# Hybrid encoder block: attention, bidirectional gated recurrence and gated feed-forward network

A Trainium2 kernel in Tile, and a series of changes to it. Each change is traced through the code, then its result is given.

The kernel normalizes 1024 tokens and 16 meta tokens, projects them to queries, keys, values and recurrent branches, runs bidirectional scans and attention, then applies an output projection and a gated feed-forward network, each with a residual add. FP32 operands of the projections are split by `split` into a high and a low float32r part, and `mm3` accumulates three products in PSUM. Most large SBUF tiles, such as `X`, `xp`, `wgrp` and `rope`, share the tag `pg` with `N_PAGES = 15` slots, while most weight loads pass through three `raw` buffers. The pool `p1a` serves the norm, key/value and query stage beside the pools `pages`, `rawp`, `kv`, `const` and `small`. Tile derives waits from the reads and writes of each tile and hands a slot on once all accesses to its tile are done.

## The inputs

The reference program's inputs, by name, type and shape:

~~~text
x: float32 [1, 1024, 1024]
meta_tokens: float32 [16, 1024]
norm1_g: float32 [1, 1024]
w_in: float32 [1, 1024, 5632]
conv_w: float32 [1, 4, 1024]
conv_b: float32 [1, 1024]
rg_wa: float32 [1, 2, 8, 128, 128]
rg_ba: float32 [1, 2, 1024]
rg_wx: float32 [1, 2, 8, 128, 128]
rg_bx: float32 [1, 2, 1024]
rg_lambda: float32 [1, 2, 1024]
q_norm_g: float32 [1, 128]
k_norm_g: float32 [1, 128]
w_out: float32 [1, 1024, 1024]
norm2_g: float32 [1, 1024]
w_ffn_in: float32 [1, 1024, 5632]
w_ffn_out: float32 [1, 2816, 1024]
~~~

## The kernel

This version passes the check below.

~~~python
import math
from contextlib import ExitStack
import concourse.bass as bass
import concourse.tile as tile
from concourse import mybir
from concourse._compat import with_exitstack
F32 = mybir.dt.float32
F32R = mybir.dt.float32r
F16 = mybir.dt.float16
BF16 = mybir.dt.bfloat16
AF = mybir.ActivationFunctionType
ALU = mybir.AluOpType
AX = mybir.AxisListType
ENG = mybir.EngineType
PSUM = bass.MemoryType.PSUM
D = 1024
T = 1024
NM = 16
NK = T + NM
HD = 128
NH = 8
NKV = 2
NB = 8
DFF = 2816
NF = DFF // 128
EPS = 1e-6
C0 = NM + 512
PG = 4 * C0
KPAD = 1152
COL_Q, COL_K, COL_XR, COL_GR, COL_GA, COL_GM = 0, 1024, 1536, 2560, 3584, 4608
N_PAGES = 15
@with_exitstack
def tile_hybrid_encoder_block(
    ctx: ExitStack,
    tc: tile.TileContext,
    x: bass.AP,
    meta_tokens: bass.AP,
    norm1_g: bass.AP,
    w_in: bass.AP,
    conv_w: bass.AP,
    conv_b: bass.AP,
    rg_wa: bass.AP,
    rg_ba: bass.AP,
    rg_wx: bass.AP,
    rg_bx: bass.AP,
    rg_lambda: bass.AP,
    q_norm_g: bass.AP,
    k_norm_g: bass.AP,
    w_out: bass.AP,
    norm2_g: bass.AP,
    w_ffn_in: bass.AP,
    w_ffn_out: bass.AP,
    ident_in: bass.AP,
    cos_in: bass.AP,
    sin_in: bass.AP,
    out: bass.AP,
):
    nc = tc.nc
    V, S, G, PE, SP = nc.vector, nc.scalar, nc.gpsimd, nc.tensor, nc.sync
    x = x[0]
    out = out[0]
    w_in = w_in[0]
    w_out = w_out[0]
    w_ffn_in = w_ffn_in[0]
    w_ffn_out = w_ffn_out[0]
    dram = ctx.enter_context(tc.tile_pool(name="dram", bufs=1, space=bass.MemoryType.DRAM))
    const = ctx.enter_context(tc.tile_pool(name="const", bufs=1))
    pages = ctx.enter_context(tc.tile_pool(name="pages", bufs=N_PAGES))
    small = ctx.enter_context(tc.tile_pool(name="small", bufs=4))
    rawp = ctx.enter_context(tc.tile_pool(name="rawp", bufs=3))
    def page(shape, dtype, name):
        return pages.tile(shape, dtype, tag="pg", name=name)
    def raw_tile(shape):
        return rawp.tile(shape, F32, tag="raw", name="raw")
    def f32(ap):
        return ap.bitcast(F32)
    def split(src, hi, lo):
        S.activation(out=hi, in_=src, func=AF.Copy)
        V.tensor_tensor(out=lo, in0=src, in1=f32(hi), op=ALU.subtract)
    def mm3(ps, terms):
        n = len(terms)
        for k, (lh, ll, rh, rl) in enumerate(terms):
            PE.matmul(out=ps, lhsT=lh, rhs=rh, start=(k == 0), stop=False)
            PE.matmul(out=ps, lhsT=lh, rhs=rl, start=False, stop=False)
            PE.matmul(out=ps, lhsT=ll, rhs=rh, start=False, stop=(k == n - 1))
    ident = const.tile([128, 128], F32, name="ident")
    SP.dma_start(out=ident, in_=ident_in)
    q_d = [dram.tile([2, HD, T], F32, name=f"q_d{h}") for h in range(NH)]
    rm_d = [dram.tile([128, T], F32, name=f"rm_d{b}") for b in range(NB)]
    mix_d = [dram.tile([128, T], F32, name=f"mix_d{h}") for h in range(NH - 1)]
    def rstd(sq_sum, n, count, scale=1.0):
        k = sq_sum.shape[1]
        v, sd, r, e = (small.tile([128, 4], F32, name=nm)[:n, :k] for nm in ("rv", "sd", "r", "re"))
        V.tensor_scalar(out=v, in0=sq_sum, scalar1=1.0 / count, scalar2=EPS, op0=ALU.mult, op1=ALU.add)
        S.activation(out=sd, in_=v, func=AF.Sqrt)
        V.reciprocal(out=r, in_=sd)
        V.tensor_tensor(out=e, in0=r, in1=r, op=ALU.mult)
        V.tensor_tensor(out=e, in0=e, in1=v, op=ALU.mult)
        V.tensor_scalar(out=e, in0=e, scalar1=-0.5 * scale, scalar2=1.5 * scale, op0=ALU.mult, op1=ALU.add)
        V.tensor_tensor(out=r, in0=r, in1=e, op=ALU.mult)
        return r
    def norm_rows(rows, n, gain, y):
        ss = small.tile([128, 1], F32, name="ss")
        S.activation(out=y, in_=rows, func=AF.Square, accum_out=ss[:n])
        r = rstd(ss[:n], n, D)
        V.scalar_tensor_tensor(out=y, in0=rows, scalar=r, in1=gain[:n], op0=ALU.mult, op1=ALU.mult)
    def real(c):
        return NM if c == 0 else 0
    kv_pool = tc.tile_pool(name="kv", bufs=1)
    kvp = kv_pool.__enter__()
    kT = kvp.tile([128, 2, NKV, NK], F32R, name="kT")
    vt = kvp.tile([128, 9, 2, NKV * HD], F16, name="vt")
    undo = kvp.tile([128, 1], F32, name="undo")
    X = [[[None, None], [None, None]], [[None, None], [None, None]]]
    for hl in range(2):
        for kh in range(2):
            X[hl][kh][0] = page([128, 4, C0], F32R, f"xn{hl}{kh}0")
            X[hl][kh][1] = page([128, 4, 512], F32R, f"xn{hl}{kh}1")
    def xs(hl, kk, c, a, b):
        return X[hl][kk // 4][c][:, kk % 4, a:b]
    psp = tc.tile_pool(name="ps1", bufs=1, space=PSUM)
    ps1 = psp.__enter__()
    def psA(name):
        return ps1.tile([128, 2, 512], F32, tag="A", bufs=3, name=name)
    def psB(name):
        return ps1.tile([128, 512], F32, tag="B", bufs=2, name=name)
    p1a_pool = tc.tile_pool(name="p1a", bufs=2)
    pa = p1a_pool.__enter__()
    g1b = pa.tile([128, D], F32, bufs=1, name="g1b")
    qgb = pa.tile([128, HD], F32, bufs=1, name="qgb")
    kgb = pa.tile([128, HD], F32, bufs=1, name="kgb")
    rope = page([128, 2, 8, HD], F32, "rope")
    cosT, sinT = rope[:, 0], rope[:, 1]
    vm = pa.tile([128, NKV * HD], F32, bufs=1, name="vm")
    xt = {}
    slots = []
    def load_x(t):
        if not slots:
            p = page([128, 2, D], F32, "xp")
            slots.extend([p[:, 0], p[:, 1]])
        d = slots.pop(0)
        if t == "m":
            xt[t] = d[:NM]
            SP.dma_start(out=xt[t], in_=meta_tokens)
        else:
            xt[t] = d
            SP.dma_start(out=d, in_=x[128 * t:128 * t + 128])
    def load_group(col):
        gp = []
        for j in range(4):
            raw = raw_tile([128, 2, 512])
            SP.dma_start(out=raw, in_=w_in[256 * j:256 * j + 256, col:col + 512].rearrange("(k p) c -> p k c", p=128))
            w = page([128, 2, 2, 512], F32R, "wgrp")
            split(raw, w[:, :, 0], w[:, :, 1])
            gp.append(w)
        return gp
    def emit_norm(t):
        n, c, o = (NM, 0, 0) if t == "m" else (128, t // 4, real(t // 4) + 128 * (t % 4))
        rows = xt.pop(t)
        y = pa.tile([128, D], F32, name="y")
        norm_rows(rows, n, g1b, y[:n])
        ps = psA("xT")
        for kk in range(8):
            PE.transpose(out=ps[:, kk // 4, n * (kk % 4):n * (kk % 4) + n], in_=y[:n, 128 * kk:128 * kk + 128], identity=ident[:n, :n])
        for kh in range(2):
            src = ps[:, kh, 0:4 * n].rearrange("p (k t) -> p k t", k=4)
            split(src, X[0][kh][c][:, :, o:o + n], X[1][kh][c][:, :, o:o + n])
    def nat_project(ps, w, c, o):
        mm3(ps, [(xs(0, kk, c, o, o + 128), xs(1, kk, c, o, o + 128), w[kk // 2][:, kk % 2, 0], w[kk // 2][:, kk % 2, 1]) for kk in range(8)])
    def swap_terms(dst, src, sn, nh):
        s4 = src.rearrange("p h (a f i) -> p h a f i", a=2, f=2)
        d4 = dst.rearrange("p h (a f i) -> p h a f i", a=2, f=2)
        n4 = sn.rearrange("p (a f i) -> p a f i", a=2, f=2)
        for f in range(2):
            V.tensor_tensor(
                out=d4[:, :, :, f], in0=s4[:, :, :, 1 - f],
                in1=n4[:, :, f].unsqueeze(1).to_broadcast([128, nh, 2, 32]), op=ALU.mult,
            )
    def head_norm_rope(ps, n, nh, gain, t, scale):
        src = ps.rearrange("p (h d) -> p h d", h=nh)
        sq = pa.tile([128, 4, HD], F32, tag="sq", bufs=2, name="sq")
        S.activation(out=sq[:n, :nh], in_=src, func=AF.Square)
        ss = small.tile([128, 4], F32, name="hs")
        V.tensor_reduce(out=ss[:n, :nh], in_=sq[:n, :nh], axis=AX.X, op=ALU.add)
        r = rstd(ss[:n, :nh], n, HD, scale)
        qn = pa.tile([128, 4, HD], F32, name="qn")
        for h in range(nh):
            V.scalar_tensor_tensor(out=qn[:n, h], in0=src[:, h], scalar=r[:, h:h + 1], in1=gain[:n], op0=ALU.mult, op1=ALU.mult)
        if t == "m":
            return qn
        qs = pa.tile([128, 4, HD], F32, tag="sq", bufs=2, name="qs")
        swap_terms(qs[:, :nh], qn[:, :nh], sinT[:, t], nh)
        V.tensor_tensor(out=qn[:, :nh], in0=qn[:, :nh], in1=cosT[:, t].unsqueeze(1).to_broadcast([128, nh, HD]), op=ALU.mult)
        V.tensor_tensor(out=qn[:, :nh], in0=qn[:, :nh], in1=qs[:, :nh], op=ALU.add)
        return qn
    def emit_kv(t, w):
        c, o, n = (0, 0, NM) if t == "m" else (t // 4, real(t // 4) + 128 * (t % 4), 128)
        ps = psB("kvps")
        nat_project(ps, w, c, o)
        if t == "m":
            S.activation(out=vm[:NM], in_=ps[:NM, 256:512], func=AF.Copy)
        else:
            S.activation(out=vf[:, t], in_=ps[:, 256:512], func=AF.Copy)
        return head_norm_rope(ps[:n, 0:256], n, NKV, kgb, t, 1.0)
    def emit_kT(t, kn):
        n, o = (NM, T) if t == "m" else (128, 128 * t)
        ps = psA("kTps")
        for h in range(NKV):
            PE.transpose(out=ps[:, 0, n * h:n * h + n], in_=kn[:n, h], identity=ident[:n, :n])
        split(ps[:, 0, 0:NKV * n].rearrange("p (h t) -> p h t", h=NKV), kT[:, 0, :, o:o + n], kT[:, 1, :, o:o + n])
    def emit_q(t, w):
        ps = psB("qps")
        nat_project(ps, w, t // 4, real(t // 4) + 128 * (t % 4))
        return head_norm_rope(ps, 128, 4, qgb, t, HD ** -0.5)
    def emit_qT(t, g, qn):
        ps = psA("qTps")
        for h in range(4):
            PE.transpose(out=ps[:, 0, 128 * h:128 * h + 128], in_=qn[:, h], identity=ident)
        st = pa.tile([128, 2, 4, 128], F32R, name="qst")
        split(ps[:, 0].rearrange("p (h t) -> p h t", h=4), st[:, 0], st[:, 1])
        for h in range(4):
            SP.dma_start(out=q_d[4 * g + h][:, :, 128 * t:128 * t + 128].rearrange("l d t -> d l t"), in_=f32(st[:, :, h]))
    load_x(0)
    SP.dma_start(out=g1b, in_=norm1_g.to_broadcast([128, D]))
    wkv = load_group(COL_K)
    load_x("m")
    load_x(1)
    SP.dma_start(out=kgb, in_=k_norm_g.to_broadcast([128, HD]))
    SP.dma_start(out=cosT, in_=cos_in)
    SP.dma_start(out=sinT, in_=sin_in)
    SP.dma_start(out=qgb, in_=q_norm_g.to_broadcast([128, HD]))
    vf = pa.tile([128, 8, NKV * HD], F32, bufs=1, name="vf")
    emit_norm(0)
    emit_norm("m")
    emit_norm(1)
    prev = None
    for t in range(8):
        if t + 2 < 8:
            load_x(t + 2)
            emit_norm(t + 2)
        cur = emit_kv(t, wkv)
        if prev is not None:
            emit_kT(*prev)
        prev = (t, cur)
    cur = emit_kv("m", wkv)
    emit_kT(*prev)
    prev = ("m", cur)
    rows = pa.tile([88, 128], F32, bufs=1, name="rows")
    SP.dma_start(out=rows[0:16], in_=rg_ba[0].rearrange("r (b c) -> (r b) c", c=128))
    SP.dma_start(out=rows[16:32], in_=rg_bx[0].rearrange("r (b c) -> (r b) c", c=128))
    SP.dma_start(out=rows[32:48], in_=rg_lambda[0].rearrange("r (b c) -> (r b) c", c=128))
    SP.dma_start(out=rows[48:80], in_=conv_w[0].rearrange("j (b c) -> (j b) c", c=128))
    SP.dma_start(out=rows[80:88], in_=conv_b.rearrange("o (b c) -> (o b) c", c=128))
    cst = const.tile([128, 88], F32, name="cst")
    cL = const.tile([128, 16], F32, name="cL")
    ncL = const.tile([128, 16], F32, name="ncL")
    def emit_consts():
        ps = psB("cps")
        PE.transpose(out=ps[:, 0:88], in_=rows, identity=ident[:88, :88])
        V.tensor_copy(out=cst, in_=ps[:, 0:88])
        lam = cst[:, 32:48]
        ng = const.tile([128, 16], F32, name="ng")
        z = const.tile([128, 16], F32, name="z")
        w = const.tile([128, 16], F32, name="lw")
        w2 = const.tile([128, 16], F32, name="lw2")
        acc = const.tile([128, 16], F32, name="lacc")
        V.tensor_scalar(out=ng, in0=lam, scalar1=-1.0, scalar2=None, op0=ALU.mult)
        V.tensor_tensor(out=z, in0=lam, in1=ng, op=ALU.min)
        S.activation(out=z, in_=z, func=AF.Exp)
        V.tensor_scalar(out=w, in0=z, scalar1=2.0, scalar2=None, op0=ALU.add)
        V.reciprocal(out=w, in_=w)
        V.tensor_tensor(out=w, in0=w, in1=z, op=ALU.mult)
        V.tensor_tensor(out=w2, in0=w, in1=w, op=ALU.mult)
        V.tensor_scalar(out=acc, in0=w2, scalar1=1.0 / 17, scalar2=1.0 / 15, op0=ALU.mult, op1=ALU.add)
        for k in (13, 11, 9, 7, 5, 3, 1):
            V.tensor_tensor(out=acc, in0=acc, in1=w2, op=ALU.mult)
            V.tensor_scalar(out=acc, in0=acc, scalar1=1.0 / k, scalar2=None, op0=ALU.add)
        V.tensor_tensor(out=acc, in0=acc, in1=w, op=ALU.mult)
        V.tensor_scalar(out=ng, in0=ng, scalar1=0.0, scalar2=None, op0=ALU.max)
        V.scalar_tensor_tensor(out=acc, in0=acc, scalar=2.0, in1=ng, op0=ALU.mult, op1=ALU.add)
        V.tensor_scalar(out=cL, in0=acc, scalar1=8.0, scalar2=None, op0=ALU.mult)
        V.tensor_scalar(out=ncL, in0=acc, scalar1=-8.0, scalar2=None, op0=ALU.mult)
    def emit_v():
        mx = small.tile([128, 2], F32, bufs=1, name="mx")
        V.memset(mx, 0.0)
        V.tensor_reduce(out=mx[:, 0:1], in_=vf, axis=AX.XY, op=ALU.max, apply_absolute_value=True)
        V.tensor_reduce(out=mx[:NM, 1:2], in_=vm[:NM], axis=AX.X, op=ALU.max, apply_absolute_value=True)
        m1 = small.tile([128, 1], F32, bufs=1, name="m1")
        V.tensor_tensor(out=m1, in0=mx[:, 0:1], in1=mx[:, 1:2], op=ALU.max)
        ma = small.tile([128, 1], F32, bufs=1, name="ma")
        G.partition_all_reduce(ma, m1, 128, bass.bass_isa.ReduceOp.absmax)
        V.tensor_scalar(out=ma, in0=ma, scalar1=1e-30, scalar2=None, op0=ALU.max)
        V.tensor_scalar(out=undo, in0=ma, scalar1=2.0 ** -28, scalar2=None, op0=ALU.mult)
        V.tensor_scalar(out=m1, in0=ma, scalar1=2.0 ** -14, scalar2=None, op0=ALU.mult)
        vsc = small.tile([128, 1], F32, bufs=1, name="vsc")
        V.reciprocal(out=vsc, in_=m1)
        V.memset(vt[:, 8], 0.0)
        for dst, src, n in ((vt[:, 0:8], vf, 128), (vt[:NM, 8:9], vm[:NM].unsqueeze(1), NM)):
            S.activation(out=dst[:, :, 0], in_=src, func=AF.Copy, scale=vsc[:n])
            V.scalar_tensor_tensor(out=dst[:, :, 1], in0=src, scalar=vsc[:n], in1=dst[:, :, 0], op0=ALU.mult, op1=ALU.subtract)
    for g in range(2):
        wq = load_group(COL_Q + 512 * g)
        for t in range(8):
            cur = emit_q(t, wq)
            if len(prev) == 2:
                emit_kT(*prev)
            else:
                emit_qT(*prev)
            prev = (t, g, cur)
        if g == 0:
            emit_v()
    emit_consts()
    emit_qT(*prev)
    p1a_pool.__exit__(None, None, None)
    p1b_pool = tc.tile_pool(name="p1b", bufs=1, reuse_waits="tile")
    pb = p1b_pool.__enter__()
    def load_block(col):
        raw = raw_tile([128, 8, 128])
        SP.dma_start(out=raw, in_=w_in[:, col:col + 128].rearrange("(k p) c -> p k c", p=128))
        w = page([128, 2, 8, 128], F32R, "wblk")
        split(raw, w[:, 0], w[:, 1])
        return w
    def feat_project(ps, w, c, a, b):
        mm3(ps, [(w[:, 0, kk], w[:, 1, kk], xs(0, kk, c, a, b), xs(1, kk, c, a, b)) for kk in range(8)])
    def project_real(ps, w):
        feat_project(ps[:, 0], w, 0, NM, C0)
        feat_project(ps[:, 1], w, 1, 0, 512)
    H0 = C0 // 2
    def load_gates(b):
        raw = pb.tile([128, 2, 2, 128], F32, name="graw")
        SP.dma_start(out=raw[:, :, 0], in_=rg_wa[0][:, b].rearrange("r c d -> c r d"))
        SP.dma_start(out=raw[:, :, 1], in_=rg_wx[0][:, b].rearrange("r c d -> c r d"))
        w = pb.tile([128, 2, 2, 2, 128], F32R, name="gw")
        split(raw, w[:, 0], w[:, 1])
        return w
    def halves(ap):
        return ap[:, 0:C0].rearrange("p (j t) -> p j t", j=2)
    def xr_project(b, w):
        pA, pB = psA("xrA"), psB("xrB")
        feat_project(pA[:, 0, 0:H0], w, 0, 0, H0)
        feat_project(pA[:, 1, 0:H0], w, 0, H0, C0)
        feat_project(pB, w, 1, 0, 512)
        xp = pb.tile([128, NK + 3], F32, name="xrp")
        G.memset(xp[:, 0:2], 0.0)
        G.memset(xp[:, NK + 2:NK + 3], 0.0)
        S.activation(out=halves(xp[:, 2:]), in_=pA[:, :, 0:H0], func=AF.Copy)
        S.activation(out=xp[:, 2 + C0:2 + NK], in_=pB, func=AF.Copy)
        xc = pb.tile([128, NK], F32, bufs=2, name="xc")
        S.activation(out=xc, in_=xp[:, 0:NK], func=AF.Identity, scale=cst[:, 48 + b:49 + b], bias=cst[:, 80 + b:81 + b])
        for j in range(1, 4):
            V.scalar_tensor_tensor(
                out=xc, in0=xp[:, j:j + NK], scalar=cst[:, 48 + 8 * j + b:49 + 8 * j + b], in1=xc, op0=ALU.mult, op1=ALU.add,
            )
        xh = pb.tile([128, 2, NK], F32R, name="xch")
        split(xc, xh[:, 0], xh[:, 1])
        return xc, xh
    def gm_project(b, w):
        pm = psA("gmA")
        project_real(pm, w)
        sg = pb.tile([128, T], F32, name="sg")
        S.activation(out=sg, in_=pm.rearrange("p j t -> p (j t)"), func=AF.Sigmoid)
        return sg
    def gr_project(b, w, sg):
        ps = psA("grA")
        project_real(ps, w)
        flat = ps.rearrange("p j t -> p (j t)")
        tg = pb.tile([128, T], F32, name="tg")
        S.activation(out=tg, in_=flat, func=AF.Square)
        V.tensor_scalar(out=tg, in0=tg, scalar1=0.044715, scalar2=1.0, op0=ALU.mult, op1=ALU.add)
        V.tensor_tensor(out=tg, in0=tg, in1=flat, op=ALU.mult)
        S.activation(out=tg, in_=tg, func=AF.Tanh, scale=math.sqrt(2.0 / math.pi))
        V.scalar_tensor_tensor(out=tg, in0=tg, scalar=1.0, in1=flat, op0=ALU.add, op1=ALU.mult)
        V.scalar_tensor_tensor(out=tg, in0=tg, scalar=0.5, in1=sg, op0=ALU.mult, op1=ALU.mult)
        return tg
    def gates(b, gw, xh):
        ri = []
        for r in range(2):
            p = page([128, 2, NK], F32, "ri")
            ri.append(p)
            for kind in range(2):
                wh, wl = gw[:, 0, r, kind], gw[:, 1, r, kind]
                bias = cst[:, 16 * kind + 8 * r + b:16 * kind + 8 * r + b + 1]
                def gate(ps, a, e):
                    mm3(ps, [(wh, wl, xh[:, 0, a:e], xh[:, 1, a:e])])
                pA = psA("gA")
                if r == 0:
                    pB = psB("gB")
                    gate(pA[:, 0, 0:H0], 0, H0)
                    gate(pA[:, 1, 0:H0], H0, C0)
                    gate(pB, C0, NK)
                    S.activation(out=halves(p[:, kind]), in_=pA[:, :, 0:H0], func=AF.Sigmoid, bias=bias)
                    S.activation(out=p[:, kind, C0:NK], in_=pB, func=AF.Sigmoid, bias=bias)
                else:
                    gate(pA[:, 0], NM, C0)
                    gate(pA[:, 1], C0, NK)
                    S.activation(out=p[:, kind, NM:NK], in_=pA.rearrange("p j t -> p (j t)"), func=AF.Sigmoid, bias=bias)
        return ri
    def decays(b, ri, xc):
        aa = []
        for r in range(2):
            p = ri[r]
            lo = 0 if r == 0 else NM
            q = page([128, 2, NK], F32, "aa")
            aa.append(q)
            rr, ii = p[:, 0, lo:NK], p[:, 1, lo:NK]
            a1, a2 = q[:, 0, lo:NK], q[:, 1, lo:NK]
            cc = slice(8 * r + b, 8 * r + b + 1)
            S.activation(out=a1, in_=rr, func=AF.Exp, scale=ncL[:, cc])
            S.activation(out=a2, in_=a1, func=AF.Square)
            S.activation(out=rr, in_=rr, func=AF.Tanh, scale=cL[:, cc])
            V.scalar_tensor_tensor(out=rr, in0=a2, scalar=1.0, in1=rr, op0=ALU.add, op1=ALU.mult)
            V.tensor_tensor(out=ii, in0=ii, in1=xc[:, lo:NK], op=ALU.mult)
        return aa
    def scans(b, ri, aa, tg):
        for r in range(2):
            rr = ri[r][:, 0, (0 if r == 0 else NM):NK]
            S.activation(out=rr, in_=rr, func=AF.Sqrt)
        for r in range(2):
            p, q = ri[r], aa[r]
            lo = 0 if r == 0 else NM
            rr, ii, a1 = p[:, 0, lo:NK], p[:, 1, lo:NK], q[:, 0, lo:NK]
            V.tensor_tensor(out=ii, in0=ii, in1=rr, op=ALU.mult)
            if r:
                rr, ii, a1 = rr[:, ::-1], ii[:, ::-1], a1[:, ::-1]
            V.tensor_tensor_scan(out=rr, data0=a1, data1=ii, initial=0.0, op0=ALU.mult, op1=ALU.add)
        hf, hb = ri[0][:, 0, NM:NK], ri[1][:, 0, NM:NK]
        V.tensor_tensor(out=hf, in0=hf, in1=hb, op=ALU.add)
        V.tensor_tensor(out=hf, in0=hf, in1=tg, op=ALU.mult)
        SP.dma_start(out=rm_d[b], in_=hf)
    w_xr = load_block(COL_XR)
    w_gm = load_block(COL_GM)
    gw = load_gates(0)
    conv = xr_project(0, w_xr)
    for b in range(NB):
        w_gr = load_block(COL_GR + 128 * b)
        sg = gm_project(b, w_gm)
        ri = gates(b, gw, conv[1])
        if b + 1 < NB:
            w_xr = load_block(COL_XR + 128 * (b + 1))
            gw = load_gates(b + 1)
        tg = gr_project(b, w_gr, sg)
        aa = decays(b, ri, conv[0])
        if b + 1 < NB:
            w_gm = load_block(COL_GM + 128 * (b + 1))
            conv = xr_project(b + 1, w_xr)
        else:
            wga = load_block(COL_GA)
        scans(b, ri, aa, tg)
    def load_head(h):
        q = page([128, 2, T], F32R, "qh")
        G.dma_start(out=q, in_=q_d[h].rearrange("l d t -> d l t"))
        return q
    ga0 = page([128, 2, T], F32, "gar")
    ps = psA("ga0")
    project_real(ps, wga)
    S.activation(out=ga0[:, 0], in_=ps.rearrange("p j t -> p (j t)"), func=AF.Copy)
    SP.dma_start(out=ga0[:, 1], in_=rm_d[0])
    p1b_pool.__exit__(None, None, None)
    psp.__exit__(None, None, None)
    p2_pool = tc.tile_pool(name="p2", bufs=2, reuse_waits="tile")
    p2 = p2_pool.__enter__()
    psp = tc.tile_pool(name="ps2", bufs=1, space=PSUM, reuse_waits="tile")
    ps2 = psp.__enter__()
    SB = [ps2.tile([128, 3, 512], F32, name=f"S{i}") for i in range(2)]
    KC = 348
    for s in SB:
        V.memset(s[:, 2, NK - 2 * KC:KC], -1e30)
    PP = [p2.tile([128, 2, KPAD], F16, bufs=1, name=f"PP{i}") for i in range(3)]
    for p in PP:
        G.memset(p[:, :, NK:KPAD], 0.0)
    n_tile = [0]
    PT = {}
    def emit_scores(h, i, q):
        kv = h // 4
        n = n_tile[0]
        n_tile[0] += 1
        s = SB[n % 2]
        pair = PP[n % 3]
        for j in range(3):
            a, e = KC * j, min(KC * j + KC, NK)
            qs = slice(128 * i, 128 * i + 128)
            mm3(s[:, j, 0:e - a], [(q[:, 0, qs], q[:, 1, qs], kT[:, 0, kv, a:e], kT[:, 1, kv, a:e])])
        nm = small.tile([128, 1], F32, name="nm")
        V.tensor_reduce(out=nm, in_=s[:, :, 0:KC], axis=AX.XY, op=ALU.max, negate=True)
        p = p2.tile([128, 3, KC], F32, name="p")
        den = small.tile([128, 1], F32, name="den")
        S.activation(out=p, in_=s[:, :, 0:KC], func=AF.Exp, bias=nm, accum_out=den)
        r = small.tile([128, 1], F32, name="pr")
        V.tensor_scalar(out=den, in0=den, scalar1=2.0 ** -14, scalar2=None, op0=ALU.mult)
        V.reciprocal(out=r, in_=den)
        pf = p.rearrange("p j k -> p (j k)")[:, 0:NK]
        S.activation(out=pair[:, 0, 0:NK], in_=pf, func=AF.Copy, scale=r)
        V.scalar_tensor_tensor(out=pair[:, 1, 0:NK], in0=pf, scalar=r, in1=pair[:, 0, 0:NK], op0=ALU.mult, op1=ALU.subtract)
        if i % 2 == 0:
            PT[h, i // 2] = p2.tile([128, 18, 256], F16, name="PT")
        SP.dma_start_transpose(
            out=PT[h, i // 2][:, :, 128 * (i % 2):128 * (i % 2) + 128], in_=pair.rearrange("p l k -> p (l k)"),
        )
    def emit_pv(h, u, gar):
        kv = h // 4
        pt = PT.pop((h, u))
        ps = ps2.tile([128, 256], F32, name="pv")
        vs = slice(HD * kv, HD * kv + HD)
        terms = [(j, 0, j) for j in range(9)] + [(j, 0, 9 + j) for j in range(9)] + [(j, 1, j) for j in range(9)]
        for n, (j, hl, m) in enumerate(terms):
            PE.matmul(out=ps, lhsT=vt[:, j, hl, vs], rhs=pt[:, m], start=(n == 0), stop=(n == len(terms) - 1))
        c = slice(256 * u, 256 * u + 256)
        V.scalar_tensor_tensor(out=gar[:, 0, c], in0=ps, scalar=undo, in1=gar[:, 0, c], op0=ALU.mult, op1=ALU.mult)
        V.tensor_tensor(out=gar[:, 1, c], in0=gar[:, 1, c], in1=gar[:, 0, c], op=ALU.add)
        if h < NH - 1:
            SP.dma_start(out=mix_d[h][:, c], in_=gar[:, 1, c])
    def ga_steps(h):
        w = load_block(COL_GA + 128 * h)
        gar = page([128, 2, T], F32, "gar")
        SP.dma_start(out=gar[:, 1], in_=rm_d[h])
        def steps():
            for c in range(2):
                ps = ps2.tile([128, 512], F32, name="gap")
                a = real(c)
                for k4 in range(4):
                    for kk in (2 * k4, 2 * k4 + 1):
                        lh, ll, rh, rl = w[:, 0, kk], w[:, 1, kk], xs(0, kk, c, a, a + 512), xs(1, kk, c, a, a + 512)
                        PE.matmul(out=ps, lhsT=lh, rhs=rh, start=(kk == 0), stop=False)
                        PE.matmul(out=ps, lhsT=lh, rhs=rl, start=False, stop=False)
                        PE.matmul(out=ps, lhsT=ll, rhs=rh, start=False, stop=(kk == 7))
                    if k4 == 3:
                        V.tensor_copy(out=gar[:, 0, 512 * c:512 * c + 512], in_=ps)
                    yield
        return gar, steps()
    M = [[[None, None], [None, None]], [[None, None], [None, None]]]
    def load_mix(kh, c):
        hs = [h for h in range(4 * kh, 4 * kh + 4) if h < NH - 1]
        raw = page([128, 4, 512], F32, "mraw")
        for j, h in enumerate(hs):
            SP.dma_start(out=raw[:, j], in_=mix_d[h][:, 512 * c:512 * c + 512])
        for hl in range(2):
            M[hl][kh][c] = page([128, 4, 512], F32R, f"M{hl}{kh}{c}")
        k = len(hs)
        split(raw[:, 0:k], M[0][kh][c][:, 0:k], M[1][kh][c][:, 0:k])
    def load_wout(n):
        ws = []
        for j in range(4):
            raw = raw_tile([128, 2, 512])
            SP.dma_start(out=raw, in_=w_out[256 * j:256 * j + 256, 512 * n:512 * n + 512].rearrange("(k p) c -> p k c", p=128))
            w = page([128, 2, 2, 512], F32R, "wo") if j < 2 else page3([128, 2, 2, 512], F32R, "wo3")
            split(raw, w[:, :, 0], w[:, :, 1])
            ws.append(w)
        return ws
    pend = []
    gar = ga0
    q = load_head(0)
    for h in range(NH):
        S.activation(out=gar[:, 0], in_=gar[:, 0], func=AF.Sigmoid)
        if h + 1 < NH:
            gar_n, steps = ga_steps(h + 1)
        else:
            gar_n, steps = None, iter(())
        for i in range(8):
            emit_scores(h, i, q)
            if i == 1 and h + 1 < NH:
                q_n = load_head(h + 1)
            next(steps, None)
            if i % 2 == 1:
                pend.append((h, i // 2, gar))
            if i % 2 == 0 and len(pend) > 1 or i % 2 == 1 and len(pend) > 2:
                emit_pv(*pend.pop(0))
            if h == NH - 1 and 3 <= i < 7:
                load_mix((i - 3) % 2, (i - 3) // 2)
        last = gar
        gar, q = gar_n, q_n
    for c in range(2):
        while pend and pend[0][1] // 2 == c:
            emit_pv(*pend.pop(0))
        cs = slice(512 * c, 512 * c + 512)
        split(last[:, 1, cs], M[0][1][c][:, 3], M[1][1][c][:, 3])
    p2_pool.__exit__(None, None, None)
    psp.__exit__(None, None, None)
    kv_pool.__exit__(None, None, None)
    p3_pool = tc.tile_pool(name="p3", bufs=1, reuse_waits="tile")
    p3 = p3_pool.__enter__()
    psp = tc.tile_pool(name="ps3", bufs=1, space=PSUM, reuse_waits="tile")
    ps3 = psp.__enter__()
    def bank(name):
        return ps3.tile([128, 512], F32, tag="bk", bufs=8, name=name)
    def page3(shape, dtype, name):
        return p3.tile(shape, dtype, tag="pg3", bufs=2, name=name)
    g2b = p3.tile([128, D], F32, name="g2b")
    SP.dma_start(out=g2b, in_=norm2_g.to_broadcast([128, D]))
    hres = []
    for t in range(8):
        ht = p3.tile([128, D], F32, name=f"h{t}")
        hres.append(ht)
    HN = [[[None, None], [None, None]], [[None, None], [None, None]]]
    def out_tile(t, n, wo):
        c, o = t // 4, 128 * (t % 4)
        ps = bank("ops")
        mm3(ps, [
            (M[0][kk // 4][c][:, kk % 4, o:o + 128], M[1][kk // 4][c][:, kk % 4, o:o + 128], wo[kk // 2][:, kk % 2, 0], wo[kk // 2][:, kk % 2, 1])
            for kk in range(8)
        ])
        hs = hres[t][:, 512 * n:512 * n + 512]
        V.tensor_tensor(out=hs, in0=hs, in1=ps, op=ALU.add)
    def norm2_rows(t):
        y = p3.tile([128, D], F32, tag="y", bufs=2, name="y2")
        norm_rows(hres[t], 128, g2b, y)
        return y
    def norm2_T(t, y):
        c, o = t // 4, 128 * (t % 4)
        for kh in range(2):
            ps = bank("hT")
            for k in range(4):
                kk = 4 * kh + k
                PE.transpose(out=ps[:, 128 * k:128 * k + 128], in_=y[:, 128 * kk:128 * kk + 128], identity=ident)
            if HN[0][kh][c] is None:
                for hl in range(2):
                    HN[hl][kh][c] = page([128, 4, 512], F32R, f"hn{hl}{kh}{c}")
            split(ps.rearrange("p (k t) -> p k t", k=4), HN[0][kh][c][:, :, o:o + 128], HN[1][kh][c][:, :, o:o + 128])
    ys = []
    for c in range(2):
        for n in range(2):
            wo = load_wout(n)
            for t in range(4 * c, 4 * c + 4):
                if n == 0:
                    SP.dma_start(out=hres[t], in_=x[128 * t:128 * t + 128])
                out_tile(t, n, wo)
                if ys:
                    norm2_T(*ys.pop(0))
                if n == 1:
                    ys.append((t, norm2_rows(t)))
    def load_ffn(f):
        ws = []
        for col in (128 * f, DFF + 128 * f):
            raw = raw_tile([128, 8, 128])
            SP.dma_start(out=raw, in_=w_ffn_in[:, col:col + 128].rearrange("(k p) c -> p k c", p=128))
            w = page([128, 2, 8, 128], F32R, "wi")
            split(raw, w[:, 0], w[:, 1])
            ws.append(w)
        raw = raw_tile([128, D])
        SP.dma_start(out=raw, in_=w_ffn_out[128 * f:128 * f + 128])
        w = page([128, 2, D], F32R, "wfo")
        split(raw, w[:, 0], w[:, 1])
        return ws[0], ws[1], w
    def ffn_in(f, wg, wu, c):
        pg, pu = bank("pg"), bank("pu")
        for ps, w in ((pg, wg), (pu, wu)):
            mm3(ps, [(w[:, 0, kk], w[:, 1, kk], HN[0][kk // 4][c][:, kk % 4], HN[1][kk // 4][c][:, kk % 4]) for kk in range(8)])
        sg = p3.tile([128, 512], F32, tag="sg", bufs=2, name="sg3")
        S.activation(out=sg, in_=pg, func=AF.Silu)
        V.tensor_tensor(out=sg, in0=sg, in1=pu, op=ALU.mult)
        cs = slice(512 * c, 512 * c + 512)
        split(sg, act[f][:, 0, cs], act[f][:, 1, cs])
    def ffn_out(f, w):
        for t in range(8):
            for n in range(2):
                ts, ns = slice(128 * t, 128 * t + 128), slice(512 * n, 512 * n + 512)
                ps = bank("po")
                mm3(ps, [(act[f][:, 0, ts], act[f][:, 1, ts], w[:, 0, ns], w[:, 1, ns])])
                V.tensor_tensor(out=hres[t][:, ns], in0=hres[t][:, ns], in1=ps, op=ALU.add)
            if f == NF - 1:
                SP.dma_start(out=out[128 * t:128 * t + 128], in_=hres[t])
        act.pop(f)
    act = {}
    wo_prev = None
    for f in range(NF):
        wg, wu, wo = load_ffn(f)
        act[f] = page3([128, 2, T], F32R, "act")
        ffn_in(f, wg, wu, 0)
        while ys:
            norm2_T(*ys.pop(0))
        ffn_in(f, wg, wu, 1)
        if wo_prev is not None:
            ffn_out(f - 1, wo_prev)
        wo_prev = wo
    ffn_out(NF - 1, wo_prev)
    p3_pool.__exit__(None, None, None)
    psp.__exit__(None, None, None)
_INS = [
    "x", "meta_tokens", "norm1_g", "w_in", "conv_w", "conv_b", "rg_wa", "rg_ba", "rg_wx", "rg_bx", "rg_lambda",
    "q_norm_g", "k_norm_g", "w_out", "norm2_g", "w_ffn_in", "w_ffn_out",
]
_OUTS = [((1, 1024, 1024), "float32")]
def _constants():
    import numpy as np
    grid_w, pairs = 64, 32
    inv = np.exp(-np.log(np.float32(10000.0)) * np.arange(pairs, dtype=np.float32) / np.float32(pairs)).astype(np.float32)
    tok = np.arange(T)
    ang = np.stack([(tok // grid_w).astype(np.float32)[:, None] * inv, (tok % grid_w).astype(np.float32)[:, None] * inv], 1)
    cos, sin = np.cos(ang).astype(np.float32), np.sin(ang).astype(np.float32)
    cos = np.stack([cos, cos], 2).reshape(8, 128, HD).transpose(1, 0, 2)
    sin = np.stack([-sin, sin], 2).reshape(8, 128, HD).transpose(1, 0, 2)
    return {
        "ident": np.eye(128, dtype=np.float32),
        "cos": np.ascontiguousarray(cos),
        "sin": np.ascontiguousarray(sin),
    }
def kernel(**inputs):
    import numpy as _np
    import concourse.bacc as _bacc
    import concourse.tile as _tile
    from concourse import mybir as _mybir
    from concourse.bass_utils import run_bass_kernel_spmd as _run
    nc = _bacc.Bacc("TRN2", target_bir_lowering=False, num_devices=1)
    arrays, args = {}, []
    for name, a in [(n, inputs[n]) for n in _INS] + list(_constants().items()):
        a = _np.ascontiguousarray(a)
        arrays[f"in_{name}_dram"] = a
        args.append(nc.dram_tensor(f"in_{name}_dram", a.shape, _mybir.dt.from_np(a.dtype), kind="ExternalInput").ap())
    for i, (shape, dtype) in enumerate(_OUTS):
        dt = _mybir.dt.from_np(_np.dtype(dtype))
        args.append(nc.dram_tensor(f"out_{i}_dram", shape, dt, kind="ExternalOutput").ap())
    with _tile.TileContext(nc) as tc:
        tile_hybrid_encoder_block(tc, *args)
    r = _run(nc, [arrays], core_ids=[0])
    got = tuple(r.results[0][f"out_{i}_dram"] for i in range(len(_OUTS)))
    return got[0]
~~~

## The check

Each version is built for the chip and then run in the instruction-level simulator with its race detector on. The run must end, and the outputs must be finite and agree with the reference within bounds. A version can fail by a data race (a PSUM bank conflict among them), a semaphore race, a deadlock, NaN or inf, wrong values, a read of memory that it has not written, or a refusal by the build. The simulator fills memory that was never written with NaN and refuses most reads of bytes that still belong to an earlier tile. Tile gives a tile its slot at its first write; tiles of one tag take their slots in the order in which the code first writes them, while other ready work may be reordered; a deadlock over slots is found when the kernel is built.

## Change 1, to the kernel above

~~~diff
--- before.py
+++ after.py
@@ -178,7 +178,7 @@
             )
     def head_norm_rope(ps, n, nh, gain, t, scale):
         src = ps.rearrange("p (h d) -> p h d", h=nh)
-        sq = pa.tile([128, 4, HD], F32, tag="sq", bufs=2, name="sq")
+        sq = pa.tile([128, 4, HD], F32, bufs=1, name="sq")
         S.activation(out=sq[:n, :nh], in_=src, func=AF.Square)
         ss = small.tile([128, 4], F32, name="hs")
         V.tensor_reduce(out=ss[:n, :nh], in_=sq[:n, :nh], axis=AX.X, op=ALU.add)
@@ -188,7 +188,7 @@
             V.scalar_tensor_tensor(out=qn[:n, h], in0=src[:, h], scalar=r[:, h:h + 1], in1=gain[:n], op0=ALU.mult, op1=ALU.mult)
         if t == "m":
             return qn
-        qs = pa.tile([128, 4, HD], F32, tag="sq", bufs=2, name="qs")
+        qs = pa.tile([128, 4, HD], F32, name="qs")
         swap_terms(qs[:, :nh], qn[:, :nh], sinT[:, t], nh)
         V.tensor_tensor(out=qn[:, :nh], in0=qn[:, :nh], in1=cosT[:, t].unsqueeze(1).to_broadcast([128, nh, HD]), op=ALU.mult)
         V.tensor_tensor(out=qn[:, :nh], in0=qn[:, :nh], in1=qs[:, :nh], op=ALU.add)
@@ -229,7 +229,7 @@
     SP.dma_start(out=cosT, in_=cos_in)
     SP.dma_start(out=sinT, in_=sin_in)
     SP.dma_start(out=qgb, in_=q_norm_g.to_broadcast([128, HD]))
-    vf = pa.tile([128, 8, NKV * HD], F32, bufs=1, name="vf")
+    vf = page([128, 8, NKV * HD], F32, "vf")
     emit_norm(0)
     emit_norm("m")
     emit_norm(1)
~~~

The change gives `sq` a single buffer and `qs` a tag of its own with the pool's two, and moves `vf` from `p1a` into a `pg` page. Two things are to be checked: whether every `xp` page that `load_x` opens can get one of the `N_PAGES` slots while `vf` is held, and whether each `sq` is fully read by `tensor_reduce` before its buffer is rewritten.

`X` takes eight `pg` pages, `wkv` four, `rope` and `vf` one each: 14 of 15. `load_x` puts two row tiles in an `xp` page: 0 and `"m"`, 1 and 2, 3 and 4, 5 and 6, then 7 alone. The last four `X` pages are first written in `emit_norm(4)`, after `norm_rows` has finished with the third `xp`, so the fourth gets the remaining slot. `emit_norm(5)` and `emit_norm(6)` need no new page and drain it, and the fifth `xp` follows. The `wq` pages then use that slot and the four that `wkv` returns after `emit_kv("m", wkv)`; `emit_v` returns `vf`.

The only writer of `sq` is the `AF.Square` activation and its only reader is `V.tensor_reduce`, both over `[:n, :nh]`. The next `sq` gets the buffer only after that reduce, which needs no second `sq`, so one buffer closes no circle. `qs` is filled for both `f` in `swap_terms` before the add reads it. `p1a` loses 8 KiB with `vf` and gains 2 KiB.

Verdict: it passes the check.

Result: the version passed the check.

## Change 2, on top of change 1

~~~diff
--- before.py
+++ after.py
@@ -126,7 +126,7 @@
         return ps1.tile([128, 512], F32, tag="B", bufs=2, name=name)
     p1a_pool = tc.tile_pool(name="p1a", bufs=2)
     pa = p1a_pool.__enter__()
-    g1b = pa.tile([128, D], F32, bufs=1, name="g1b")
+    g1b = page([128, D], F32, "g1b")
     qgb = pa.tile([128, HD], F32, bufs=1, name="qgb")
     kgb = pa.tile([128, HD], F32, bufs=1, name="kgb")
     rope = page([128, 2, 8, HD], F32, "rope")
~~~

The change moves `g1b`, the broadcast gain of the first norm, from its own buffer in `p1a` into a `pg` page. Two things are to be checked: whether the `xp` pages of `load_x` can still get slots while `g1b`, `vf`, `rope`, `wkv` and `X` hold theirs, and whether `g1b` keeps its page until the last `emit_norm` has read it.

In code order the `pg` tag is first written by the `xp` of tiles 0 and `"m"`, `g1b`, four `wgrp` pages, the `xp` of tiles 1 and 2, `rope`, four `X` pages in `emit_norm(0)`, `vf` in `emit_kv(0, wkv)`, the `xp` of tiles 3 and 4, and four `X` pages in `emit_norm(4)`. Those three `xp` pages return once `norm_rows` has read them. What stays is 1 + 4 + 1 + 4 + 1 + 4 = 15 when `load_x(5)` needs a fourth `xp`.

`g1b` is read in every `emit_norm`, the last being `emit_norm(7)`, so it keeps its page, but tile 7 is loaded after tile 5. `wkv` and `vf` are still needed by `emit_kv` of tiles 5 to 7, which read what `emit_norm` of those tiles writes; `rope` and `X` serve the later `emit_q` calls. Every holder waits for rows that have no page. The `wgrp` pages of `wq` queue behind this `xp`, so three `raw` tiles stay unsplit and a fourth finds no buffer. Nothing can move.

Verdict: it deadlocks.

Result: the version deadlocked.

~~~text
DeadlockException: Deadlock detected!
Tile raw_911 (needed by I-912, InstDMACopy from kernel.py::152) is waiting for a slot of tag 'raw' (without tag= or offset=, a tile's tag is its name) of pool 'rawp' (bufs=3); all of that tag's slots are held by raw_896, raw_901, raw_906.
Tile xp_479 (needed by I-480, InstDMACopy from kernel.py::147) is waiting for a slot of tag 'pg' of pool 'pages' (bufs=15); all of that tag's slots are held by g1b_114, rope_117, vf_149, wgrp_124, wgrp_129, wgrp_134, wgrp_139, xn000_100, xn001_101, xn010_102, xn011_103, xn100_104, xn101_105, xn110_106, xn111_107.
If the tiles on a line above must be live at the same time, raise bufs= for their tag or give some of them another tag.
  line 711, in kernel: with _tile.TileContext(nc) as tc:
~~~

## Change 3, to the kernel above

~~~diff
--- before.py
+++ after.py
@@ -129,30 +129,29 @@
     g1b = pa.tile([128, D], F32, bufs=1, name="g1b")
     qgb = pa.tile([128, HD], F32, bufs=1, name="qgb")
     kgb = pa.tile([128, HD], F32, bufs=1, name="kgb")
-    rope = page([128, 2, 8, HD], F32, "rope")
-    cosT, sinT = rope[:, 0], rope[:, 1]
+    cosT = pa.tile([128, 8, HD], F32, bufs=1, name="cosT")
+    sinT = pa.tile([128, 8, HD], F32, bufs=1, name="sinT")
     vm = pa.tile([128, NKV * HD], F32, bufs=1, name="vm")
     xt = {}
-    slots = []
     def load_x(t):
-        if not slots:
-            p = page([128, 2, D], F32, "xp")
-            slots.extend([p[:, 0], p[:, 1]])
-        d = slots.pop(0)
         if t == "m":
-            xt[t] = d[:NM]
-            SP.dma_start(out=xt[t], in_=meta_tokens)
+            p = pa.tile([128, D], F32, bufs=1, name="xm")
+            SP.dma_start(out=p[:NM], in_=meta_tokens)
+            xt[t] = p[:NM]
         else:
-            xt[t] = d
-            SP.dma_start(out=d, in_=x[128 * t:128 * t + 128])
+            if t % 2 == 0:
+                p = page([128, 2, D], F32, "xp")
+                xt[t], xt[t + 1] = p[:, 0], p[:, 1]
+            SP.dma_start(out=xt[t], in_=x[128 * t:128 * t + 128])
     def load_group(col):
         gp = []
-        for j in range(4):
-            raw = raw_tile([128, 2, 512])
-            SP.dma_start(out=raw, in_=w_in[256 * j:256 * j + 256, col:col + 512].rearrange("(k p) c -> p k c", p=128))
-            w = page([128, 2, 2, 512], F32R, "wgrp")
-            split(raw, w[:, :, 0], w[:, :, 1])
-            gp.append(w)
+        for j in range(2):
+            raw = page([128, 4, 512], F32, "wraw")
+            SP.dma_start(out=raw, in_=w_in[512 * j:512 * j + 512, col:col + 512].rearrange("(k p) c -> p k c", p=128))
+            for i in range(2):
+                w = page([128, 2, 2, 512], F32R, "wgrp")
+                split(raw[:, 2 * i:2 * i + 2], w[:, :, 0], w[:, :, 1])
+                gp.append(w)
         return gp
     def emit_norm(t):
         n, c, o = (NM, 0, 0) if t == "m" else (128, t // 4, real(t // 4) + 128 * (t % 4))
@@ -178,7 +177,7 @@
             )
     def head_norm_rope(ps, n, nh, gain, t, scale):
         src = ps.rearrange("p (h d) -> p h d", h=nh)
-        sq = pa.tile([128, 4, HD], F32, tag="sq", bufs=2, name="sq")
+        sq = pa.tile([128, 4, HD], F32, name="sq")
         S.activation(out=sq[:n, :nh], in_=src, func=AF.Square)
         ss = small.tile([128, 4], F32, name="hs")
         V.tensor_reduce(out=ss[:n, :nh], in_=sq[:n, :nh], axis=AX.X, op=ALU.add)
~~~

The change moves `cosT`, `sinT` and the meta-token rows into `p1a` buffers, pairs `x` tiles per page, stages `load_group` through `wraw` pages and drops the explicit tag of `sq`. Two things are to be checked: whether the `wraw` and `wgrp` pages always find slots among the `N_PAGES`, and whether `p1a` fits in SBUF beside `pages`, `rawp`, `kv` and the other open pools.

`X` holds eight pages and `wkv` four, and `rope` no longer takes one, so 12 are held over the `emit_kv` loop and an `xp` page makes 13. In `load_group` one `wraw` and two `wgrp` bring 12 to 15. The second `wraw` takes the slot of the first once its two `split` calls have read it, and the last two `wgrp` take pages of the preceding group after its final projection, which needs no page. The slots suffice.

`p1a` has `bufs=2` by default. Per partition it holds `g1b` 4 KiB, `qgb` and `kgb` 1, `cosT` and `sinT` 8, `vm` 1, `xm` 4, two `y` 8, the `sq` tag 4, two `qn` 4, two `qst` 8, `vf` 8 and `rows` 0.5, over 50 KiB together. Beside it stand 15 pages of 8448 bytes, 123.75 KiB, `rawp` with 12 and `kv` with more than 25. The SBUF page of the Trainium skill gives about 208 KiB usable, which leaves less than 47 before `const` and `small` are counted. `p1a` cannot be placed, and the build refuses.

Verdict: the build refuses it.

Result: the version was refused by the build.

~~~text
ValueError: Not enough space for pool "p1a" with 50.5 kb per partition, max_allocated=0 in MemoryType.SB. There was 44.28125 kb per partition left
  Pool allocated at kernel.py:128
  line 711, in kernel: tile_hybrid_encoder_block(tc, *args)
~~~

## Change 4, on top of change 1

~~~diff
--- before.py
+++ after.py
@@ -126,7 +126,7 @@
         return ps1.tile([128, 512], F32, tag="B", bufs=2, name=name)
     p1a_pool = tc.tile_pool(name="p1a", bufs=2)
     pa = p1a_pool.__enter__()
-    g1b = pa.tile([128, D], F32, bufs=1, name="g1b")
+    g1b = page([128, D], F32, "g1b")
     qgb = pa.tile([128, HD], F32, bufs=1, name="qgb")
     kgb = pa.tile([128, HD], F32, bufs=1, name="kgb")
     rope = page([128, 2, 8, HD], F32, "rope")
@@ -229,7 +229,7 @@
     SP.dma_start(out=cosT, in_=cos_in)
     SP.dma_start(out=sinT, in_=sin_in)
     SP.dma_start(out=qgb, in_=q_norm_g.to_broadcast([128, HD]))
-    vf = page([128, 8, NKV * HD], F32, "vf")
+    vf = pa.tile([128, 8, NKV * HD], F32, bufs=1, name="vf")
     emit_norm(0)
     emit_norm("m")
     emit_norm(1)
~~~

The change moves `g1b` from `p1a` into a `pg` page and returns `vf` from a page to a single buffer in `p1a`. Two things are to be checked: whether `p1a`, holding `vf` beside separate `sq` and `qs` buffers, fits in SBUF, and whether the `xp` pages of `load_x` can get slots while `g1b`, `rope`, `wkv` and `X` hold theirs.

`p1a` holds per partition `qgb` and `kgb` 1 KiB, `vm` 1, two `y` 8, one `sq` 2, two `qs` 4, two `qn` 4, two `qst` 8, `vf` 8 and `rows` 0.5, together 36.5 KiB. Beside it are 15 pages of 8448 bytes, 123.75 KiB, `rawp` with 12, `kv` with 25.3, and `const` and `small` with under 3. That is under 201 KiB, below the 208 KiB that the Trainium skill's SBUF page calls usable.

When `load_x(5)` needs the fourth `xp`, the earlier three have been read by `norm_rows`, and the holders are `g1b`, `rope`, four `wgrp` of `wkv` and eight `X` pages: 14 of 15. The `xp` takes the last slot. `emit_norm(5)` and `emit_norm(6)` write `X` pages that have their slots and then free it for the `xp` of tile 7. After `emit_norm(7)` both that page and `g1b` return, and `emit_kv("m", wkv)` ends the use of `wkv`. The four `wgrp` of the first `wq` therefore get pages, those of the second take the two pages left and then pages of the first after its last `emit_q`, which needs no page, and no holder waits for a page behind it.

Verdict: it passes the check.

Result: the version passed the check.
